# A change to a kernel

A Trainium2 kernel in raw Bass. Each change is traced through the code before it is run; then its result is given, and at the end why.

## The inputs

From the reference program:

~~~python
D_MODEL = 1024
BATCH = 1
SEQ = 128
DEPTH = 2
DEC_BATCH = 1
DEC_SEQ = 512
PAST_LEN = 128
GRID_W = 64
ROPE_BASE = 10000.0
NORM_EPS = 1e-6
NEG_INF = -1e30
QBLOCK = 128
N_BRANCH = 4
BRANCH_W = 256
RET_H = 4
RET_DK = 64
RET_DV = 64
RET_CHUNK = 128
WIN_HQ = 4
WIN_HKV = 2
WIN_HD = 64
WINDOW = 128
WIN_BLOCK = 128
DIFF_H = 4
DIFF_D = 32
DIFF_DV = 2 * DIFF_D
MLA_H = 4
MLA_NOPE = 64
MLA_ROPE = 32
MLA_V = 64
MLA_QRANK = 256
MLA_KVRANK = 128
D_FF = 2816
CONV_W = 3
IN_SPLITS = (RET_H * RET_DK, RET_H * RET_DK, RET_H * RET_DV, RET_H * RET_DV, WIN_HQ * WIN_HD, WIN_HKV * WIN_HD, WIN_HKV * WIN_HD, DIFF_H * 2 * DIFF_D, DIFF_H * 2 * DIFF_D, DIFF_H * DIFF_DV, MLA_QRANK, MLA_KVRANK, MLA_ROPE)
IN_WIDTH = sum(IN_SPLITS)
kernel_name = 'hybrid_diffusion_step'
~~~

The reference program's inputs, by name, type and shape:

~~~text
x_prompt: float32 [1, 128, 1024]
x_sample: float32 [1, 512, 1024]
state_ret: float32 [1, 2, 2, 4, 64, 64]
cache_win_k: float32 [1, 2, 128, 2, 64]
cache_win_v: float32 [1, 2, 128, 2, 64]
cache_diff_k: float32 [1, 2, 128, 4, 64]
cache_diff_v: float32 [1, 2, 128, 4, 64]
cache_mla_ckv: float32 [1, 2, 128, 128]
cache_mla_krope: float32 [1, 2, 128, 32]
c: float32 [1, 1024]
c_ctx: float32 [1024]
w_mod: float32 [2, 1024, 6144]
b_mod: float32 [2, 6144]
g_mix: float32 [2, 1024]
w_in: float32 [2, 1024, 2720]
ret_decay: float32 [2, 2, 4]
win_sink: float32 [2, 4]
diff_lambda: float32 [2, 4, 32]
g_diff: float32 [2, 64]
g_mla_q: float32 [2, 256]
w_mla_uq: float32 [2, 256, 384]
g_mla_kv: float32 [2, 128]
w_mla_ukv: float32 [2, 128, 512]
w_branch: float32 [2, 4, 256, 1024]
w_gate: float32 [2, 1024, 4096]
b_gate: float32 [2, 4096]
w_out: float32 [2, 1024, 1024]
g_ffn: float32 [2, 1024]
w_up: float32 [2, 1024, 5632]
b_up: float32 [2, 5632]
w_conv: float32 [2, 3, 5632]
b_conv: float32 [2, 5632]
w_down: float32 [2, 2816, 1024]
g_final: float32 [1024]
~~~

## The kernel

This version passes the check below. Parts that the changes do not touch are left out, as marked.

~~~python
import math
from contextlib import ExitStack
import numpy as np
import concourse.bass as bass
from concourse import mybir
F32 = mybir.dt.float32
F32R = mybir.dt.float32r
ACT = mybir.ActivationFunctionType
ALU = mybir.AluOpType
AX = mybir.AxisListType
P = 128
D = 1024
KD = D // P
DEPTH = 2
CTX = 128
LAT = 512
TOK = CTX + LAT
T = TOK // P
NL = LAT // P
HALF = TOK // 2
PAST = 128
KEYS = TOK + PAST
# ... lines 23 to 26 left out
FFT = D_FF // P
BW = 256
IN_W = 2720
NB = 4
SCALES = {1: 64 ** -0.5, 2: 32 ** -0.5, 3: 96 ** -0.5}
BANK = 512
PADDED = TOK + 2
# ... lines 34 to 39 left out
ACT_SLOTS = 10
# ... lines 41 to 55 left out
    at, where = 0, {}
    for name, n in CONST_COLS.items():
        where[name] = (at, n)
# ... lines 59 to 61 left out
    where, n = const_at()
# ... lines 63 to 88 left out
MOD_ORDER = [i for p in range(4) for i in (p, p + 4)] + list(range(8, 24))
PAIR_AT = {(g, dh, kh): 4 * g + 2 * dh + kh for g in range(2) for dh in range(2) for kh in range(2)}
def weight_units(li):
    mod = iter(MOD_ORDER[8 if li else 0:])
# ... lines 93 to 115 left out
PARTS = (slice(0, CUT), slice(CUT, TOK))
# ... lines 117 to 132 left out
HOME = unit_homes()
# ... lines 134 to 164 left out
N_MAPS, N_HEADS = len(MAPS), len(HEADS)
EARLY = 10
DIRECT_MOD = 14
def fill_order(br):
    n, at = br - 1, (8, 14, 18)[br - 1]
    gate = lambda c: ("gate", 16 * n + c)
    branch = lambda c: ("branch", 16 * n + c)
    mod, row = (lambda k: ("mod", at + k)), (lambda k: ("mod_row", at + k))
# ... lines 173 to 181 left out
    for k, where in enumerate((5, 13, 21, 29) if br == 2 else (5, 13, 21, 29, 35, 41)):
# ... lines 183 to 194 left out
FILL_BANK = {("gate", c): 7 for c in list(range(EARLY)) + [16]}
for br in (1, 2, 3):
    for q, item in enumerate(item for step in FILL[br] for item in step):
        FILL_BANK[item] = (7, 5)[(q + (br == 2)) % 2]
# ... lines 199 to 215 left out
def build(nc, a, outs):
    (y_prompt, y_sample, o_state, o_win_k, o_win_v, o_diff_k, o_diff_v, o_ckv, o_krope) = outs
    where, n_const = const_at()
    ctx = ExitStack()
    with ctx:
        slab = nc.alloc_sbuf_tensor("slab", [P, (nc.sbuf_usable_end - 1344) // 4], F32)
        top = [1536]
        def at(name, shape, dtype=F32, offset=None):
            size = int(np.prod(shape[1:])) * 4
            if offset is None:
                offset = top[0]
                top[0] += (size + 31) // 32 * 32
            assert offset + size <= nc.sbuf_usable_end - 64, (name, offset + size)
            return nc.alloc_sbuf_tensor_at(name, shape, dtype, offset=offset)
# ... lines 230 to 236 left out
        CONST = top[0]
# ... lines 238 to 243 left out
        mod = at("mod", [P, 48, 2])
# ... lines 245 to 258 left out
        g_mq = at("g_mq", [P, BW])
        g_mkv = at("g_mkv", [P, P])
        st5 = at("st5", [P, 4, 20])
        stat = at("stat", [P, 7, 8])
        eps_c = at("eps_c", [P, 1])
        token = at("token", [P, 1])
        BASE = (top[0] + 31) // 32 * 32
        Z0, Z1, TMP, PR, PTR, OR, FM, OTR = (BASE + b for b in (0, 10240, 20480, 26624, 36864, 41984, 47104, 69632))
        NT = BASE + 53760
        z = [at("z0", [P, T, 512], offset=Z0), at("z1", [P, T, 512], offset=Z1)]
        z5 = at("z5", [P, T, 160], offset=FM + 12288)
        sq_q = at("sq_q", [P, T, BW], offset=FM + 15488)
        z_mq = at("z_mq", [P, T, 384], offset=Z1)
        v_mla = at("v_mla", [P, T + 1, BW], offset=Z0 + T * 160 * 4)
        rope_tmp = {1: at("rope1", [P, NL, 384], offset=TMP), 2: at("rope2", [P, NL, 512], offset=PR),
                    3: at("rope3", [P, NL, 4, 32], offset=TMP), 4: at("rope4", [P, NL, 1, 32], offset=FM + 20608)}
        dprod = at("dprod", [P, 2, 32], offset=TMP + 4096)
        decay_f = at("decay_f", [P, 4, P], offset=TMP)
        decay_b = at("decay_b", [P, 4, P], offset=TMP + 2048)
        probs = at("probs", [P, 4, TOK], offset=PR)
        probs_x = at("probs_x", [P, 2, TOK], offset=FM + 15488)
        probs_t = at("probs_t", [P, 2, T, P], offset=PTR)
        probs_u = {br: at(f"probs_u{br}", [P, 2, T, P], offset=o) for br, o in ((1, FM + 11264), (2, Z0), (3, Z1))}
        o_sq = at("o_sq", [P, 2, TOK], offset=Z0 + 5120)
        o_rms = at("o_rms", [P, 2, TOK], offset=PTR)
# ... lines 284 to 286 left out
        ret_g = at("ret_g", [P, 2, TOK], offset=PTR)
        sq_kv = at("sq_kv", [P, T, P], offset=PTR)
        rqk = at("rqk", [P, 4, TOK], offset=FM)
        dmask = at("dmask", [P, 4, P], offset=FM + 10240)
        qdec = at("qdec", [P, 4, P], offset=FM + 12288)
        kd = at("kd", [P, 2, 8, 64], offset=FM + 14336)
        states = at("states", [P, 2, NL, 2, 64], offset=FM + 18432)
# ... lines 294 to 296 left out
        wq_t, wk_t = at("wq_t", [P, 2, TOK], offset=FM), at("wk_t", [P, 2, KEYS], offset=FM + 5120)
        dq_t, dk_t = at("dq_t", [P, 2, TOK], offset=FM), at("dk_t", [P, 2, KEYS], offset=FM + 5120)
        mq_t, mk_t = at("mq_t", [P, 4, TOK], offset=FM), at("mk_t", [P, 4, KEYS], offset=FM + 10240)
        cq_t, ckv_t = at("cq_t", [P, 2, TOK], offset=PR), at("ckv_t", [P, KEYS], offset=PR + 5120)
        o_t = [at("o_t0", [P, 2, TOK], offset=OTR), at("o_t1", [P, 2, TOK], offset=OR)]
        w_br = at("w_br", [P, 2, D], offset=OTR + 5120)
        gprod = at("gprod", [P, TOK], offset=OTR + 13312)
        rows = at("rows", [P, 4, P], offset=OTR + 17920)
        dlam = at("dlam", [P, 4, 32], offset=OTR + 19968)
        mod_row = at("mod_row", [P, 2, 256], offset=OTR + 17920)
        gs = at("gs", [P, 4, HALF], offset=TMP)
        mix_hi = at("mix_hi", [P, KD, TOK], F32R, offset=BASE)
        mix_lo = at("mix_lo", [P, KD, TOK], F32R, offset=BASE + 20480)
        sig = at("sig", [P, 2, TOK], offset=BASE + 57344)
        w_hi.append(at("w_hi_up", [P, 2048], F32R, offset=BASE + 40960))
        w_lo.append(at("w_lo_up", [P, 2048], F32R, offset=BASE + 49152))
        raw += [at(f"raw_early{i}", [P, 2048], offset=BASE + o) for i, o in enumerate((40960, 49152, 0, 8192))]
        o3_hi, o3_lo = at("o3_hi", [P, 2, TOK], F32R, offset=OTR), at("o3_lo", [P, 2, TOK], F32R, offset=OR)
        w3_hi, w3_lo = at("w3_hi", [P, 2, D], F32R, offset=BASE + 49152), at("w3_lo", [P, 2, D], F32R, offset=OTR + 5120)
        w2_hi = [at(f"w2_hi{i}", [P, 2, 256], F32R, offset=o) for i, o in
                 enumerate((CONST + 4 * where["mprev"][0], CONST + 4 * where["mprev"][0] + 2048, CONST + 4 * where["c16"][0], Z0))]
# ... lines 318 to 323 stand in the diff
        xn0 = at("xn0", [P, T, D], offset=BASE + 20480)
        xn = at("xn", [P, 2, D], offset=BASE + 57344)
        hn = at("hn", [P, 2, D], offset=BASE + 65536)
# ... lines 327 to 333 stand in the diff
        FB = BASE + 57344
        u_pad = at("u_pad", [P, 2, 2, UB], offset=FB)
        conv = at("conv", [P, 2, PADDED], offset=FB + 10304)
        usig = at("usig", [P, PADDED], offset=FB + 15456)
        act = at("act", [P, PADDED], offset=FB + 18048)
        y_tm = at("y_tm", [P, T, D], offset=BASE + 57344)
        g_fin = at("g_fin", [P, D], offset=H_HI)
        crow = at("crow", [16, P], offset=BASE + 16384)
        def c(name, lo=0, hi=None):
            s, n = where[name]
            return const[:, s + lo:s + (n if hi is None else hi)]
        ident = c("ident")
        ps = ctx.enter_context(nc.psum_tensor("ps", [P, 8 * BANK], F32))
        def state_of(r, n):
            return state0[:, r] if n == (0, NL - 1)[r] else states[:, r, n]
        def bank(b, lo=0, hi=BANK):
            return ps[:, b * BANK + lo:b * BANK + hi]
        def mod_col(i):
            return FILL_BANK[("mod", i)] * BANK
# ... lines 353 to 360 left out
        def row_cols(t):
            return slice(t * P, t * P + P)
# ... lines 363 to 366 left out
        BMOD, GMIX, GFFN, BGATE, BUP, BCONV, GDIFF, WCONV = 0, 48, 56, 64, 96, 140, 184, (185, 229, 273)
        class Signal:
            def __init__(self, name, per_layer=1):
                self.sem, self.per = ctx.enter_context(nc.semaphore(name)), per_layer
# ... lines 371 to 387 left out
        branch_loaded = Signal("branch_loaded", 16 * NB)
        x_stored, x_loaded = Signal("x_stored", 16), Signal("x_loaded", 16 * T)
        g_mm, g_out = Signal("gate_chunk_product", 48), Signal("gate_chunk_ready", 48)
        b_mm, b_read, acc_sum = Signal("branch_chunk_product", 48), Signal("branch_chunk_gated", 48), Signal("gated_sum", 32)
# ... lines 392 to 409 left out
        pv_mm, oev_done = Signal("pv_product", N_HEADS // 2), Signal("heads_out", 3 * T)
        prep_in, prep_act, prep_done = Signal("mla_sums", 2), Signal("mla_by_scalar", 4), Signal("mla_normed")
        MLA_ITEMS = 4 + 1 + T + 2 + 4 + (T + 1) + 4
        mla_mm, mla_done = Signal("mla_product", MLA_ITEMS), Signal("mla_ready", MLA_ITEMS)
        gate_mm, br_mm, gate_sig, gate_read = (Signal(n, 8) for n in ("gate_product", "branch_product", "gate_tanh", "gate_read"))
# ... lines 415 to 420 stand in the diff
        grow_t, grow_c, rows_saved, grow_in = Signal("gate_rows_turned"), Signal("gate_rows_copied"), Signal("gate_rows_saved", 16), Signal("gate_rows_loaded", 64)
        pads_done = Signal("pads_zeroed")
        up_mm, up_done = Signal("up_product", FFT), Signal("up_ready", FFT)
        cv_done, sg_done, af_done = Signal("conv_ready", FFT), Signal("mlp_sigmoid", FFT), Signal("mlp_product", FFT)
        ah_done, al_done = Signal("act_high", FFT), Signal("act_ready", FFT)
# ... lines 426 to 430 left out
        vstep, vstart = Signal("vector_step"), Signal("vector_start")
        def counts(li):
            def now(sig, k):
                assert k > 0
                return li * sig.per + k
# ... lines 436 to 442 left out
        def query(br, t, h, m):
            cols = slice(t * P, t * P + P)
# ... lines 445 to 484 left out
        TAIL = 6 * BANK + 256
# ... lines 486 to 650 left out
        def _(pe):
# ... lines 652 to 660 left out
            for li in range(DEPTH):
# ... lines 662 to 673 left out
                def product3(outs2, w_hl, w_at, x_hl, x_at, first, final):
                    for q, (wi, xi) in enumerate(((0, 0), (0, 1), (1, 0))):
                        for out, at_ in zip(outs2, x_at):
                            ins = mm(out, w_at(w_hl[wi]), at_(x_hl[xi]), start=first and q == 0, stop=final and q == 2)
                    return ins
# ... lines 679 to 740 left out
                def first_product(turns):
                    n = G_COLS[0][1]
                    w_hl = [None, None]
# ... lines 744 to 760 left out
                def in_product(g, between=None, behind=()):
                    n, base = G_COLS[g][1], Z_BASE[g]
                    for half in range(2):
                        if (g, half) == (0, 0):
                            pe.wait_ge(lo_vec.sem, 1)
                            w_hl = [w[part_slot(li, 0)][:].rearrange("p (k n) -> p k n", k=4) for w in (w_hi, w_lo)]
                        else:
                            w_hl = split_unit("in", (g, half))
# ... lines 769 to 816 left out
                def gate_chunk(q, ks=range(KD)):
                    n, m, half = chunk_at(q)
                    w_hl = split_unit("gate", (n, m // 2))
                    cols = slice(half * HALF, half * HALF + HALF)
                    for k in ks:
                        last = product3([bank(FILL_BANK[("gate", q)], 0, HALF)], w_hl, lambda w: w[:, k, m % 2 * P:(m % 2 + 1) * P], (h_hi[:, k, cols], h_lo[:, k, cols]),
                                        [lambda ap: ap], k == 0, k == KD - 1)
                    if KD - 1 in ks:
                        last.then_inc(g_mm.sem, 1)
# ... lines 826 to 846 stand in the diff
                        sig, count = left_bank(other)
                        pe.wait_ge(sig.sem, now(sig, count))
                    mod_form = mod_direct if item[0] == "mod" and item[1] >= DIRECT_MOD else mod_unit
                    {"gate": gate_chunk, "branch": branch_chunk, "mod": mod_form, "mod_row": mod_transpose}[item[0]](item[1], **part)
                def attention(br, ahead=None):
                    head0 = 4 * T * (br - 1)
                    for i in range(STEPS):
                        for a_ in range(0 if i == 0 else i + 2, min(i + 3, 4 * T), 2) if br == 1 and i % 2 == 0 else ():
# ... lines 855 to 858 left out
                            for col, k0, n in runs:
                                for odd in range(2):
                                    last = mm(bank(score_bank(a_ + odd), col, col + n), query(br, t, h + odd, 0), keys(br, h + odd, 0, k0, n),
# ... lines 862 to 890 left out
                        if LAG + 1 <= i <= 4 * T + LAG and (i - LAG) % 2 == 0:
# ... lines 892 to 894 left out
                            if h == 0 and a_:
                                pe.wait_ge(oev_done.sem, now(oev_done, T * (br - 1) + t))
# ... lines 897 to 904 left out
                        if LAG <= i < 4 * T + LAG:
# ... lines 906 to 914 left out
                            for j in range(nb):
                                at_ = ps[:, TAIL:TAIL + P] if j == 4 else bank(pt_bank(br, a_), j * P, j * P + P)
# ... lines 917 to 965 left out
                for i in range(T + 1):
# ... lines 967 to 985 left out
                    if i:
# ... lines 987 to 992 left out
                        at_ = lambda j, odd: ps[64 * odd:64 * odd + 64, (4 + t % 2) * BANK + j * P:(4 + t % 2) * BANK + (j + 1) * P]
# ... lines 994 to 1107 left out
                def gate_tile(m):
                    w_hl = split_unit("gate", (3, m // 2))
# ... lines 1110 to 1141 left out
                def out_sweep(dh, kh, tiles):
                    w_hl = split_unit("out", (dh, kh))
# ... lines 1144 to 1166 left out
                def up_tile(j):
                    w_hl = split_unit("up", j)
# ... lines 1169 to 1183 left out
                def first_up(j, tokens):
                    w_hl = split_unit("up", j)
                    cols = PARTS[tokens]
# ... lines 1187 to 1201 left out
                def down_sweep(g, dh, kh, tiles, ks=None):
# ... lines 1203 to 1205 left out
                    w_hl = split_unit("down", (g, dh, kh))
                    ups = min(FFT, j0 + nj + AHEAD)
                    for t in tiles:
# ... lines 1209 to 1212 left out
                            pe.wait_ge(down_read.sem, now(down_read, 2 * T * g + t + 1))
                        if kh == 0 and dh == 1 and t >= 3 and (g, 0, 1) in PAIR_AT and li + 1 < DEPTH:
                            sig, count = ahead_read(li + 1, PAIR_AT[g, 0, 1])
                            pe.wait_ge(sig.sem, count)
                            pe.wait_ge(mvec_done.sem, counts(li + 1)(mvec_done, 1))
                        at_ = slice(t * P + (t > 0), t * P + (t > 0) + P)
                        for k4 in ks:
                            k = kh * nk + k4
                            if dh == 0 and t == 0:
                                pe.wait_ge(al_done.sem, now(al_done, j0 + k + 1))
                            sl = (j0 + k) % ACT_SLOTS
                            for q, (xi, wi) in enumerate(((0, 0), (0, 1), (1, 0))):
                                last = mm(bank(b), (a_hi, a_lo)[xi][:, sl, at_], w_hl[wi][:, k4, :],
# ... lines 1226 to 1228 left out
                        elif kh == 0 and t == T - 1:
# ... lines 1230 to 1232 left out
                def turn_mod_vectors():
                    pe.wait_ge(rows_in.sem, counts(li + 1)(rows_in, 16 * N_ROWS))
                    tr(bank(7, 0, 64), rows[0:64, 0, :], ident[0:64, 0:64]).then_inc(mvec_t.sem, 1)
# ... lines 1236 to 1259 left out
        def _(sc):
# ... lines 1261 to 1271 left out
            for li in range(DEPTH):
# ... lines 1273 to 1275 left out
                def round_unit():
# ... lines 1277 to 1287 left out
                    act_(w_hi[part_slot(li, s)][:, 0:n], raw[HOME[u]][:, 0:n], ACT.Copy).then_inc(hi_done.sem, 1)
                def round_quarter(q):
# ... lines 1290 to 1297 left out
                    ins = act_(w_hi[part_slot(li, s)][:, q * n:(q + 1) * n], raw[HOME[u]][:, q * n:(q + 1) * n], ACT.Copy)
# ... lines 1299 to 1325 left out
                def row_modulated(which, t):
# ... lines 1327 to 1330 left out
                    for k in range(KD // 2):
                        src = bank(TURN_BANK[which][t][k // 4], k % 4 * P, k % 4 * P + P)
                        ins = act_(hn[:, t % 2, k * P:(k + 1) * P], src, ACT.Identity, scale=scl[:, i, k, w:w + 1], bias=mod[:, 24 * i + k, w:w + 1])
# ... lines 1334 to 1403 left out
                def take_gate(q):
                    n, m, half = chunk_at(q)
# ... lines 1406 to 1411 left out
                def attention(br):
                    head0 = 4 * T * (br - 1)
                    for i in range(STEPS):
# ... lines 1415 to 1430 left out
                        if LAG <= i < 4 * T + LAG:
# ... lines 1432 to 1442 left out
                            ins = act_(turned(a_).rearrange("p b q -> p (b q)")[:, 0:min(nk, BANK)], bank(pt_bank(br, a_), 0, min(nk, BANK)), ACT.Copy)
                            if nk > BANK:
                                ins = act_(turned(a_)[:, 4, :], ps[:, TAIL:TAIL + P], ACT.Copy)
# ... lines 1446 to 1498 left out
                for t in range(T):
# ... lines 1500 to 1505 left out
                    act_(o_t[0][:, :, t * P:(t + 1) * P], src, ACT.Copy).then_inc(ro_done.sem, 1)
                round_unit()
                sc.wait_ge(branch_loaded.sem, now(branch_loaded, 16))
                act_(w0_hi[:].rearrange("p k n -> p (k n)"), w_br[:].rearrange("p k n -> p (k n)"), ACT.Copy).then_inc(w0_high.sem, 1)
# ... lines 1510 to 1517 left out
                for r in range(3):
                    sc.wait_ge(qk_mm.sem, now(qk_mm, r + 1))
                    if r == 2:
                        for half_ in range(2):
                            for g in range(2):
                                ins = act_(wk_t[64 * half_:64 * half_ + 64, g, :], ps[64 * g:64 * g + 64, 2 * BANK:2 * BANK + KEYS], ACT.Copy)
                        ins.then_inc(qk_done.sem, 1)
                    else:
                        act_(wq_t[:, r, :], bank((4, 0)[r], 0, TOK), ACT.Copy).then_inc(qk_done.sem, 1)
                take_gate(9)
# ... lines 1528 to 1533 stand in the diff
                sc.wait_ge(z_done.sem, now(z_done, 4 * T))
                store(o_diff_k[0, one].rearrange("l p h d -> p (l h d)"), z[0][:, 0, 256:512])
# ... lines 1536 to 1549 left out
                for r in range(4):
                    sc.wait_ge(qk_mm.sem, now(qk_mm, 3 + r + 1))
                    if r >= 2:
                        act_(dk_t[:, r - 2, :], bank((2, 4)[r - 2], 0, KEYS), ACT.Copy).then_inc(qk_done.sem, 1)
                    else:
                        act_(dq_t[:, r, :], bank((4, 0)[r], 0, TOK), ACT.Copy).then_inc(qk_done.sem, 1)
# ... lines 1556 to 1563 left out
                def take(dst, rows_, n, src=None):
# ... lines 1565 to 1567 left out
                    act_(dst, ps[0:rows_, b * BANK:b * BANK + n] if src is None else src(b), ACT.Copy).then_inc(mla_done.sem, 1)
# ... lines 1569 to 1595 left out
                def mix_high(m):
                    sc.wait_ge(mix_acc.sem, now(mix_acc, m + 1))
                    act_(mix_hi[:, m, :], acc[:, m, :], ACT.Copy, scale=0.5).then_inc(mix_h.sem, 1)
                def load_x(t):
                    sc.wait_ge(mix_done.sem, now(mix_done, -(-(t + 1) * D // TOK)))
# ... lines 1601 to 1610 left out
                sc.wait_ge(oev_done.sem, now(oev_done, 3 * T))
                act_(o3_hi[:].rearrange("p k n -> p (k n)"), o_t[1][:].rearrange("p k n -> p (k n)"), ACT.Copy).then_inc(o3_high.sem, 1)
                gate_tanh(0)
                sc.wait_ge(branch_loaded.sem, now(branch_loaded, 16 * NB))
                act_(w3_hi[:].rearrange("p k n -> p (k n)"), w_br[:].rearrange("p k n -> p (k n)"), ACT.Copy).then_inc(w3_high.sem, 1)
                sc.wait_ge(grow_t.sem, now(grow_t, 1))
                act_(gate_row[0:KD, :], ps[0:KD, 7 * BANK:8 * BANK], ACT.Copy).then_inc(grow_c.sem, 1)
# ... lines 1618 to 1641 left out
                for kind, j in MLP:
                    if kind == "up":
# ... lines 1644 to 1647 left out
                        for part in range(2):
                            bias = vcol[:, BUP + FFT * part + j:BUP + FFT * part + j + 1]
                            u = u_pad[:, j % 2, part, :]
                            edge, b0, b1 = (CUT, s4 + part, s4 + part + 2) if j < 2 else (HALF, s4 + 2 * part, s4 + 2 * part + 1)
                            for d0, b, c0, n in ((1, b0, 0, CTX), (2 + CTX, b0, CTX, edge - CTX), (2 + edge, b1, 0, TOK - edge)):
                                ins = act_(u[:, d0:d0 + n], bank(b, c0, c0 + n), ACT.Identity, bias=bias)
                        ins.then_inc(up_done.sem, 1)
                    if nxt[0] < N_SPLIT and (kind, j) != ("up", 0):
                        round_unit()
                    if kind == "up":
                        sc.wait_ge(cv_done.sem, now(cv_done, j + 1))
                        if j:
                            sc.wait_ge(af_done.sem, now(af_done, j))
                        act_(usig[:], conv[:, 1, :], ACT.Sigmoid).then_inc(sg_done.sem, 1)
                        sc.wait_ge(af_done.sem, now(af_done, j + 1))
                        if j >= ACT_SLOTS:
                            before = next(g_ for g_, (a0, n_) in enumerate(UP_GROUPS) if a0 <= j - ACT_SLOTS < a0 + n_)
                            sc.wait_ge(down_mm.sem, now(down_mm, 2 * T * (before + 1)))
                        act_(a_hi[:, j % ACT_SLOTS, :], act[:], ACT.Copy).then_inc(ah_done.sem, 1)
                assert nxt[0] == N_SPLIT
                root_table()
                sc.wait_ge(cache_out.sem, now(cache_out, 16 * 10))
            for t in range(T - 1):
                row_rms("end", t, y_tm[:, t, :])
                if t == 0:
# ... lines 1673 to 1681 left out
        def _(ve):
            V = nc.vector
            tt, ts, stt = V.tensor_tensor, V.tensor_scalar, V.scalar_tensor_tensor
            V.memset(ones[:], 1.0).then_inc(made.sem, 1)
            V.memset(eps_c[:], EPS).then_inc(made.sem, 1)
            V.memset(lam_init[:], LAM0).then_inc(made.sem, 1)
            V.memset(cond_c[:], 0.0).then_inc(made.sem, 1)
            ve.wait_ge(made.sem, 4)
            ve.wait_ge(cond_t.sem, 1)
            V.tensor_copy(cond[:], bank(7, 0, 16)).then_inc(cond_raw.sem, 1)
# ... lines 1692 to 1696 left out
            V.tensor_copy(cond_c[:, :, 2:4], cond_k).then_inc(cond_done.sem, 1)
            step = Steps()
            def take_vectors(li):
                ve.wait_ge(vec_t.sem, counts(li)(vec_t, 1))
                V.tensor_copy(vcol[:], bank(7 if li else 6, 0, 317)).then_inc(vec_done.sem, 1)
# ... lines 1702 to 1704 left out
            def row_rstd(n, t):
                ve.wait_ge(rms_done.sem, n)
                V.reciprocal(st5[:, 1, t:t + 1], st5[:, 0, t:t + 1]).then_inc(rstd_done.sem, 1)
            for li in range(DEPTH):
                now = counts(li)
                def take_mod(i):
                    ve.wait_ge(mod_t.sem, now(mod_t, i - 7))
                    c0 = mod_t_col(i)
                    tt(mod[:, 2 * i:2 * i + 2, :], ps[:, c0:c0 + 4].rearrange("p (m w) -> p m w", m=2),
                       vcol[:, BMOD + 2 * i:BMOD + 2 * i + 2].unsqueeze(2).to_broadcast([P, 2, 2]), ALU.add).then_inc(mod_done.sem, 1)
                def take_direct(i):
                    ve.wait_ge(mod_mm.sem, now(mod_mm, i + 1))
                    V.transpose(mod_turned[:, 0:2, :].rearrange("p b r -> p (b r)"), ps[:, mod_col(i):mod_col(i) + 64]).then_inc(vstep.sem, 1)
                    ve.wait_ge(vstep.sem, step())
                    tt(mod[:, 2 * i:2 * i + 2, :], mod_turned[:, 0:2, 0:2],
                       vcol[:, BMOD + 2 * i:BMOD + 2 * i + 2].unsqueeze(2).to_broadcast([P, 2, 2]), ALU.add).then_inc(mod_done.sem, 1)
                def take_ahead(n):
                    ve.wait_ge(mvec_done.sem, li + 2)
                    ve.wait_ge(mod_mm.sem, counts(li + 1)(mod_mm, n + 1))
                    c0, i, half = ahead_col(n), MOD_ORDER[n], slice(2 * (n % 2), 2 * (n % 2) + 2)
                    V.transpose(mod_turned[:, half, :].rearrange("p b r -> p (b r)"), ps[:, c0:c0 + 64]).then_inc(vstep.sem, 1)
                    ve.wait_ge(vstep.sem, step())
                    sig, count = ahead_read(li + 1, n)
                    tt(mod[:, 2 * i:2 * i + 2, :], mod_turned[:, half, 0:2],
# ... lines 1729 to 1733 left out
                def take_pair(p):
# ... lines 1735 to 1737 left out
                    V.transpose(mod_turned[:].rearrange("p b r -> p (b r)"), ps[:, c0:c0 + P]).then_inc(vstep.sem, 1)
                    ve.wait_ge(vstep.sem, step())
                    for second in range(2):
                        i = p + 4 * second
                        ins = tt(mod[:, 2 * i:2 * i + 2, :], mod_turned[:, 2 * second:2 * second + 2, 0:2],
                                 mcol[:, 2 * i:2 * i + 2].unsqueeze(2).to_broadcast([P, 2, 2]), ALU.add)
                    ins.then_inc(mod_done.sem, 1)
# ... lines 1745 to 1750 left out
                def channel_modulated(k):
                    ve.wait_ge(turn_mm.sem, k + 1)
                    for w, c0, c1 in WHOLE:
                        ins = ts(t1[:, k % 2, c0:c1], bank(5, c0, c1), scl[:, 0, k, w:w + 1], mod[:, k, w:w + 1], ALU.mult, ALU.add)
                    ins.then_inc(t1_done.sem, 1)
                def channel_low(k):
                    ve.wait_ge(hh_done.sem, k + 1)
                    tt(h_lo[:, k, :], t1[:, k % 2, :], h_hi[:, k, :].bitcast(F32), ALU.subtract).then_inc(h_done.sem, 1)
                def row_modulated(layer, which, t):
# ... lines 1760 to 1763 left out
                    for k in range(KD // 2, KD):
                        src = bank(TURN_BANK[which][t][k // 4], k % 4 * P, k % 4 * P + P)
                        ins = ts(hn[:, t % 2, k * P:(k + 1) * P], src, scl[:, i, k, w:w + 1], mod[:, 24 * i + k, w:w + 1], ALU.mult, ALU.add)
                    ins.then_inc(t1_done.sem, 1)
# ... lines 1768 to 1841 left out
                def rope(zv, n, w, cos, sin, tmp, ready):
                    cosv = cos.rearrange("p (t c) -> p t c", t=NL)
                    sinv = sin.rearrange("p (t c) -> p t c", t=NL)
                    for t in range(NL):
                        ready(t + 1)
                        for i in range(4):
                            lo, other = i * w, (i ^ 1) * w
                            ins = tt(tmp[:, t, :, lo:lo + w], zv[:, t, :, other:other + w],
# ... lines 1850 to 1854 left out
                        ins = tt(zv[:, t], zv[:, t], tmp[:, t], ALU.add)
                    return ins
                def take_branch(q):
                    n, m, half = chunk_at(q)
# ... lines 1859 to 1862 left out
                        stt(to, to, 1.0, bank(FILL_BANK[("branch", q)], 0, HALF), ALU.add, ALU.mult).then_inc(b_read.sem, 1)
                    else:
                        part = gprod[:, half * HALF:(half + 1) * HALF]
                        stt(part, gs[:, q % 4, :], 1.0, bank(FILL_BANK[("branch", q)], 0, HALF), ALU.add, ALU.mult).then_inc(b_read.sem, 1)
# ... lines 1867 to 1984 left out
                def centre(ap, n):
# ... lines 1986 to 1989 left out
                    tt(ap, ap, st5[:, 1, 0:n].unsqueeze(2).to_broadcast([P, n, 64]), ALU.subtract).then_inc(vc_done.sem, 1)
# ... lines 1991 to 2010 left out
                V.tensor_copy(state_c[:].rearrange("p c d -> p (c d)"), bank(4, 0, 256)).then_inc(st_out.sem, 1)
                for r in range(2):
                    for n in (range(1, NL) if r == 0 else range(NL - 2, -1, -1)):
                        before, t = (n - 1, n) if r == 0 else (n + 1, n + 2)
                        for j in range(2):
                            ins = stt(states[:, r, n, j, :], state_of(r, before)[:, j, :], cdec[:, 2 * r + j:2 * r + j + 1],
                                      u_at(t, r)[:, j, :], ALU.mult, ALU.add)
                        if r == 1 and n == 0:
                            ins.then_inc(s_done.sem, 1)
                        else:
                            ins.then_inc(vstep.sem, 1)
# ... lines 2022 to 2035 left out
                def widen(rec):
                    V.reciprocal(st5[:, 3, :], st5[:, 2, :]).then_inc(vstep.sem, 1)
                    ve.wait_ge(vstep.sem, step())
                    return V.tensor_copy(rec[:].rearrange("p a j d -> p (a j) d"), st5[:, 3, :].unsqueeze(2).to_broadcast([P, 4 * T, 64]))
                flat = lambda ap: ap.rearrange("p k n -> p (k n)")
                ve.wait_ge(w0_high.sem, now(w0_high, 1))
                tt(flat(w3_lo[:]), flat(w_br[:]), flat(w0_hi[:]).bitcast(F32), ALU.subtract).then_inc(w0_done.sem, 1)
                ve.wait_ge(rv_act.sem, now(rv_act, 1))
                widen(ret_rec).then_inc(rx_done.sem, 1)
                for c2 in range(2):
                    ve.wait_ge(rx_mm.sem, now(rx_mm, c2 + 1))
                    tt(ret_g[:, c2, :], ret_g[:, c2, :], bank(5, 0, TOK), ALU.mult).then_inc(rx_read.sem, 1)
                    ve.wait_ge(rx_read.sem, now(rx_read, c2 + 1))
                    stt(o_t[0][:, c2, :], o_t[0][:, c2, :], 0.5, ret_g[:, c2, :], ALU.mult, ALU.mult).then_inc(ret_o.sem, 1)
                rope(z[0][:, 1:T, 0:384].rearrange("p t (n c) -> p t n c", c=64), 6, 16, c("c16"), c("s16"),
                     rope_tmp[1][:].rearrange("p t (n c) -> p t n c", c=64),
                     lambda t: ve.wait_ge(z_done.sem, now(z_done, 2 * T + t + 1))).then_inc(rope_done.sem, 1)
                ve.wait_ge(ret_o.sem, now(ret_o, 2))
                V.tensor_copy(flat(o0_hi[:]), flat(o_t[0][:])).then_inc(o0_high.sem, 1)
# ... lines 2055 to 2060 stand in the diff
                ve.wait_ge(prep_act.sem, now(prep_act, 1))
                V.tensor_reduce(st5[:, 0, 0:T], sq_q[:], AX.X, ALU.add).then_inc(prep_in.sem, 1)
                low_weights(("gate", (1, 0)), 1024, 2048, li)
                ve.wait_ge(prep_act.sem, now(prep_act, 2))
                V.reciprocal(st5[:, 0, 0:T], st5[:, 1, 0:T]).then_inc(vstep.sem, 1)
# ... lines 2066 to 2071 left out
                V.tensor_reduce(st5[:, 0, T:2 * T], sq_kv[:], AX.X, ALU.add).then_inc(prep_in.sem, 1)
# ... lines 2073 to 2075 left out
                V.reciprocal(st5[:, 0, T:2 * T], st5[:, 1, T:2 * T]).then_inc(vstep.sem, 1)
# ... lines 2077 to 2081 left out
                ve.wait_ge(branch_loaded.sem, now(branch_loaded, 48))
                for i in range(4):
                    ins = V.tensor_copy(w2_hi[i][:], w_br[:, :, 256 * i:256 * i + 256])
                ins.then_inc(w2_high.sem, 1)
# ... lines 2086 to 2090 left out
                for c2 in range(2):
                    ve.wait_ge(mla_done.sem, now(mla_done, 5 + T + c2 + 1))
                    stt(o_t[0][:, c2, :], o_t[0][:, c2, :], vcol[:, GDIFF:GDIFF + 1], o_rms[:, c2, :], ALU.mult, ALU.mult).then_inc(diff_o.sem, 1)
                ve.wait_ge(w2_high.sem, now(w2_high, 1))
                for i in range(4):
                    cols = slice(256 * i, 256 * i + 256)
                    ins = tt(w3_lo[:, :, cols], w_br[:, :, cols], w2_hi[i][:].bitcast(F32), ALU.subtract)
                ins.then_inc(w2_done.sem, 1)
                ve.wait_ge(mla_mm.sem, now(mla_mm, MLA_ITEMS))
                ve.wait_ge(diff_o.sem, now(diff_o, 2))
                V.tensor_copy(o2_hi[:].rearrange("p k n -> p (k n)"), o_t[0][:].rearrange("p k n -> p (k n)")).then_inc(o2_high.sem, 1)
                ve.wait_ge(o2_high.sem, now(o2_high, 1))
                tt(o2_lo[:].rearrange("p k n -> p (k n)"), o_t[0][:].rearrange("p k n -> p (k n)"), o2_hi[:].rearrange("p k n -> p (k n)").bitcast(F32), ALU.subtract)\
                    .then_inc(o2_done.sem, 1)
# ... lines 2105 to 2114 left out
                for m in range(KD):
# ... lines 2116 to 2121 left out
                    stt(mix_lo[:, m, :], acc[:, m, :], 0.5, mix_hi[:, m, :].bitcast(F32), ALU.mult, ALU.subtract).then_inc(mix_done.sem, 1)
                ve.wait_ge(x_loaded.sem, now(x_loaded, 16 * T))
                ve.wait_ge(grow_in.sem, now(grow_in, 32))
                def add_rows(t, dh, parts, gated, done, n):
                    cols = slice(dh * BANK, dh * BANK + BANK)
                    tt(parts[:, n % 2, :], bank(ROW_BANK[dh][t]), grow[:, min(t, 1), cols], ALU.mult).then_inc(gated.sem, 1)
                    ve.wait_ge(gated.sem, now(gated, n))
                    tt(x[:, t, cols], x[:, t, cols], parts[:, n % 2, :], ALU.add).then_inc(done.sem, 1)
# ... lines 2130 to 2138 left out
                for col, n in ((0, 1), (1 + CTX, 1), (UB - 2, 2)):
                    ins = V.memset(u_pad[:, :, :, col:col + n], 0.0)
                ins.then_inc(pads_done.sem, 1)
                def conv_tile(j):
                    ve.wait_ge(up_done.sem, now(up_done, j + 1))
                    for part in range(2):
                        col = lambda b0: vcol[:, b0 + FFT * part + j:b0 + FFT * part + j + 1]
                        u, cv = u_pad[:, j % 2, part, :], conv[:, part, :]
                        ts(cv, u[:, 0:PADDED], col(WCONV[0]), col(BCONV), ALU.mult, ALU.add).then_inc(vstep.sem, 1)
                        ve.wait_ge(vstep.sem, step())
                        stt(cv, u[:, 1:1 + PADDED], col(WCONV[1]), cv, ALU.mult, ALU.add).then_inc(vstep.sem, 1)
                        ve.wait_ge(vstep.sem, step())
                        ins = stt(cv, u[:, 2:2 + PADDED], col(WCONV[2]), cv, ALU.mult, ALU.add)
                        if part == 0:
                            ins.then_inc(vstep.sem, 1)
                            ve.wait_ge(vstep.sem, step())
                    ins.then_inc(cv_done.sem, 1)
                    ve.wait_ge(cv_done.sem, now(cv_done, j + 1))
                    ve.wait_ge(sg_done.sem, now(sg_done, j + 1))
                    tt(act[:], conv[:, 1, :], usig[:], ALU.mult).then_inc(vstep.sem, 1)
                    ve.wait_ge(vstep.sem, step())
                    tt(act[:], act[:], conv[:, 0, :], ALU.mult).then_inc(af_done.sem, 1)
                    ve.wait_ge(ah_done.sem, now(ah_done, j + 1))
                    tt(a_lo[:, j % ACT_SLOTS, :], act[:], a_hi[:, j % ACT_SLOTS, :].bitcast(F32), ALU.subtract).then_inc(al_done.sem, 1)
                def take_down(g, dh, t):
                    n = 2 * T * g + T * dh + t + 1
                    ve.wait_ge(down_mm.sem, now(down_mm, n))
                    add_rows(t, dh, part_down, down_read, x_down, n)
                def take_mod_vectors():
                    ve.wait_ge(mvec_t.sem, 1)
                    V.tensor_copy(mcol[:], bank(7, 0, 64)).then_inc(mvec_done.sem, 1)
# ... lines 2170 to 2187 left out
            def y_rows(t):
                ve.wait_ge(rstd_done.sem, ROW_BASE[li, "end"] + t + 1)
                for half in range(2 if t == T - 1 else 0):
                    cols = slice(half * BANK, half * BANK + BANK)
                    stt(y_tm[:, t, cols], x[:, t, cols], st5[:, 1, t:t + 1], g_fin[:, cols], ALU.mult, ALU.mult).then_inc(y_done.sem, 1)
# ... lines 2193 to 2230 left out
~~~

## The check

Each version is built for the chip and then run in the instruction-level simulator with its race detector on. The run must end, and the outputs must be finite and agree with the reference within bounds. A version can fail by a data race, a semaphore race, a deadlock, NaN or inf, wrong values, a read of memory that it has not written, or a refusal by the build. The simulator fills memory that was never written with NaN and refuses most reads of bytes that still belong to an earlier tile.

## Change 1, to the kernel above

~~~diff
--- before.py
+++ after.py
@@ -318,6 +318,10 @@
         o2_hi, o2_lo = at("o2_hi", [P, 2, TOK], F32R, offset=Z1 + 5120), at("o2_lo", [P, 2, TOK], F32R, offset=OTR)
         w0_hi = at("w0_hi", [P, 2, D], F32R, offset=Z1)
         o0_hi, o0_lo = at("o0_hi", [P, 2, TOK], F32R, offset=FM + 16384), at("o0_lo", [P, 2, TOK], F32R, offset=OTR)
+        o1_hi, o1_lo = at("o1_hi", [P, 2, TOK], F32R, offset=CONST + 4 * where["mprev"][0]), at("o1_lo", [P, 2, TOK], F32R, offset=OR)
+        w1_hi = [at("w1_hi", [P, 2, 512], F32R, offset=OTR + 16128)]
+        w1_hi += [at(f"w1_hi{m}", [P, 2, P], F32R, offset=o) for m, o in
+                  ((4, TMP + 5120), (5, FM + 11264), (6, FM + 21120), (7, CONST + 4 * where["s16"][0]))]
         x_saved = nc.dram_tensor("x_saved", [P, T, D], F32).ap()
         gate_rows = nc.dram_tensor("gate_rows", [DEPTH, 2, 2, D], F32).ap()
         t1 = at("t1", [P, 2, TOK], offset=NT + 5120)
@@ -327,7 +331,7 @@
         part_out = at("part_out", [P, 2, BANK], offset=BASE + 73728)
         part_down = at("part_down", [P, 2, BANK], offset=BASE + 51392)
         grow = at("grow", [P, 2, D], offset=BASE + 77984)
-        mod_turned = at("mod_turned", [P, 4, 32], offset=BASE + 86208)
+        mod_turned = at("mod_turned", [P, 4, 32], offset=BASE + 85504)
         gate_row = at("gate_row", [P, BANK], offset=BASE + 85504)
         a_hi = at("a_hi", [P, ACT_SLOTS, PADDED], F32R, offset=BASE)
         a_lo = at("a_lo", [P, ACT_SLOTS, PADDED], F32R, offset=BASE + 25696)
@@ -415,6 +419,7 @@
         o3_high, o3_done, w3_high, w3_done = (Signal(n) for n in ("last_heads_high", "last_heads_ready", "last_branch_high", "last_branch_ready"))
         w2_high, w2_done, o2_high, o2_done = (Signal(n) for n in ("third_branch_high", "third_branch_ready", "third_heads_high", "third_heads_ready"))
         w0_high, w0_done, o0_high, o0_done = (Signal(n) for n in ("first_branch_high", "first_branch_ready", "first_heads_high", "first_heads_ready"))
+        w1_high, w1_done, o1_high, o1_done = (Signal(n) for n in ("second_branch_high", "second_branch_ready", "second_heads_high", "second_heads_ready"))
         tables_back = Signal("tables_loaded_again")
         mix_acc, mix_h, mix_done = Signal("mixed_sum", 8), Signal("mixed_high", 8), Signal("mixed_ready", 8)
         out_mm, out_half, out_read, x_out = Signal("out_product", 2 * T), Signal("out_first_half", 2), Signal("out_gated", 2 * T), Signal("x_after_mixers", 2 * T)
@@ -826,21 +831,19 @@
                 def branch_chunk(q):
                     n, m, half = chunk_at(q)
                     cols = slice(half * HALF, (half + 1) * HALF)
-                    if n != 1:
-                        for done in ((w0_done, o0_done), None, (w2_done, o2_done))[n]:
-                            pe.wait_ge(done.sem, now(done, 1))
-                        high = (w0_hi[:, :, m * P:(m + 1) * P], None, w2_hi[m // 2][:, :, m % 2 * P:(m % 2 + 1) * P])[n]
-                        w_hl = [high, w3_lo[:, :, m * P:(m + 1) * P]]
-                        o_hl = ((o0_hi, o0_lo), None, (o2_hi, o2_lo))[n]
-                        for k in range(2):
-                            last = product3([bank(FILL_BANK[("branch", q)], 0, HALF)], w_hl, lambda w: w[:, k], [o[:, k, cols] for o in o_hl],
-                                            [lambda ap: ap], k == 0, k == 1)
-                        last.then_inc(b_mm.sem, 1)
-                        return
-                    pe.wait_ge(branch_loaded.sem, now(branch_loaded, 16 * (n + 1)))
+                    for done in ((w0_done, o0_done), (w1_done, o1_done), (w2_done, o2_done))[n]:
+                        pe.wait_ge(done.sem, now(done, 1))
+                    if n == 0:
+                        high = w0_hi[:, :, m * P:(m + 1) * P]
+                    elif n == 1:
+                        high = w1_hi[0][:, :, m * P:(m + 1) * P] if m < 4 else w1_hi[m - 3][:]
+                    else:
+                        high = w2_hi[m // 2][:, :, m % 2 * P:(m % 2 + 1) * P]
+                    w_hl = [high, w3_lo[:, :, m * P:(m + 1) * P]]
+                    o_hl = ((o0_hi, o0_lo), (o1_hi, o1_lo), (o2_hi, o2_lo))[n]
                     for k in range(2):
-                        last = mm(bank(FILL_BANK[("branch", q)], 0, HALF), w_br[:, k, m * P:(m + 1) * P], o_t[n % 2][:, k, half * HALF:(half + 1) * HALF],
-                                  start=k == 0, stop=k == 1)
+                        last = product3([bank(FILL_BANK[("branch", q)], 0, HALF)], w_hl, lambda w: w[:, k], [o[:, k, cols] for o in o_hl],
+                                        [lambda ap: ap], k == 0, k == 1)
                     last.then_inc(b_mm.sem, 1)
                 def fill(item, **part):
                     for other in ahead_on_bank(item):
@@ -1528,6 +1531,8 @@
                 sc.wait_ge(cache_out.sem, now(cache_out, 16 * 6))
                 attention(1)
                 load_branch(1)
+                sc.wait_ge(oev_done.sem, now(oev_done, T))
+                act_(o1_hi[:].rearrange("p k n -> p (k n)"), o_t[1][:].rearrange("p k n -> p (k n)"), ACT.Copy).then_inc(o1_high.sem, 1)
                 round_unit()
                 take_z(3)
                 round_unit()
@@ -2055,6 +2060,17 @@
                 ve.wait_ge(o0_high.sem, now(o0_high, 1))
                 tt(flat(o0_lo[:]), flat(o_t[0][:]), flat(o0_hi[:]).bitcast(F32), ALU.subtract).then_inc(o0_done.sem, 1)
                 attention(1)
+                ve.wait_ge(o1_high.sem, now(o1_high, 1))
+                tt(flat(o1_lo[:]), flat(o_t[1][:]), flat(o1_hi[:]).bitcast(F32), ALU.subtract).then_inc(o1_done.sem, 1)
+                ve.wait_ge(branch_loaded.sem, now(branch_loaded, 32))
+                pieces = [(w1_hi[0], slice(0, 512))] + [(w1_hi[m - 3], slice(m * P, (m + 1) * P)) for m in range(4, KD)]
+                for high, cols in pieces:
+                    ins = V.tensor_copy(high[:], w_br[:, :, cols])
+                ins.then_inc(w1_high.sem, 1)
+                ve.wait_ge(w1_high.sem, now(w1_high, 1))
+                for high, cols in pieces:
+                    ins = tt(w3_lo[:, :, cols], w_br[:, :, cols], high[:].bitcast(F32), ALU.subtract)
+                ins.then_inc(w1_done.sem, 1)
                 rope(z[0][:, 1:T, :].rearrange("p t (n c) -> p t n c", c=32), 16, 8, c("c8"), c("s8"),
                      rope_tmp[2][:].rearrange("p t (n c) -> p t n c", c=32),
                      lambda t: ve.wait_ge(z_done.sem, now(z_done, 3 * T + t + 1))).then_inc(rope_done.sem, 1)
~~~

### Trace

1. The hunks, in order.
 - Allocation: `o1_hi` at `mprev` (5120 bytes), `o1_lo` at `OR`, `w1_hi[0]` at `OTR + 16128` (4096 bytes), and four 1024-byte pieces at `TMP + 5120`, `FM + 11264`, `FM + 21120` and `s16`.
 - `mod_turned` moves from `BASE + 86208` to `BASE + 85504`.
 - Four new signals.
 - PE `branch_chunk`: the n = 1 path becomes three-term and waits on `w1_done` and `o1_done`; its wait on `branch_loaded` goes.
 - ScalarE: a wait on `oev_done` T, then a copy into `o1_hi`.
 - VectorE, after `attention(1)`: writes of `o1_lo`, the `w1_hi` pieces and `w3_lo`.

2. The new pieces around FM and TMP. `TMP + 5120` is BASE+25600..26624; `gs` takes 4·320·4 = 5120 bytes from TMP and stops at 25600, and PR begins at 26624. `FM + 11264`: `dk_t` is FM+5120 plus 2·768·4 = 6144, so it ends at 11264. `z5` begins at FM+12288, and the piece ends there. `probs_u[1]` does start at FM+11264, but `attention(1)` has finished with it: the new ScalarE copy waits for `oev_done` T, and VectorE waits for `o1_high` first. `FM + 21120`: `rope4` is FM+20608 plus 512, ending exactly at 21120; the piece ends at 22144, inside FM's 22528. These three fit to the byte against the later users of that region.

3. `o1_lo` on `OR`. `o_t[1]` is also at `OR`, with the same shape. The `tt` into `o1_lo` reads `o_t[1]` element by element at the address it writes, in fp32. ScalarE must have read it first: `ve.wait_ge(o1_high.sem, now(o1_high, 1))` gives that. Operand legality is that of `o0_lo` on `OTR`: fp32 inputs, an F32R output, all in SBUF from partition 0.

4. `w3_lo` under the PE. Could VectorE overwrite `w3_lo` while n = 0 chunks still read it? The n = 0 chunks are fills of attention 1 (`n, at = br - 1`), and `take_branch` on VectorE consumes them. Its waits and its place in `attention(1)` are in left-out lines, so that order is not fully visible. Within the new block, `w1_high` is waited for before the subtraction, and the last copy's increment follows the earlier copies in VectorE's strict FIFO. PE starts n = 1 after `w1_done` and `o1_done`; `w1_done` covers the removed `branch_loaded` wait, because VectorE itself waits for 32.

5. `o1_hi` against branch 2. It covers `mprev` to +5120, and `w2_hi[0]`, `w2_hi[1]` cover its first 4096 bytes. VectorE writes `w2_hi` after `branch_loaded` 48. Whether that load waits for the last n = 1 product is in a left-out line, as are the const column widths and the reload behind `tables_back`. No finding rests on those.

6. `w1_hi[0]` against neighbours. OTR is BASE+69632, so the piece is BASE+85760..89856. `gprod` ends at OTR+13312+2560 = BASE+85504. `mod_turned` now is BASE+85504..86016, sharing 85760..86016 with the piece. `take_direct` writes only `mod_turned[:, 0:2, :]`, 64 columns, 256 bytes, ending at 85760. So a direct modulation in attention 2 stays clear of the weights. `mod_row` (OTR+17920) shares bytes with the piece as well; modulations numbered from `DIRECT_MOD` = 14 go direct, and br = 2 starts at 14, so the row form belongs to br = 1.

7. `mod_turned` at its new place against the rest. `grow` is `[P, 2, D]` at BASE+77984: 2·1024·4 = 8192 bytes, ending at 86176. The old place, 86208, lay just past that end. The new place, 85504..86016, lies inside it. Does `grow` hold live data when `mod_turned` is written? (85504 − 77984)/4 = 1880, so `mod_turned` covers `grow[:, 1, 856:984]`.

8. Following the users. `add_rows` multiplies by `grow[:, min(t, 1), cols]`; `take_down` calls it for every g, dh, t, with no fresh copy of `grow` in its printed lines. For t ≥ 1 and dh = 1 it reads `grow[:, 1, 512:1024]`, which contains 856..983. `take_ahead(n)` in layer 0 writes `mod_turned[:, half, :]`: n even gives columns 856..919, n odd gives 920..983.

9. Is `take_ahead` perhaps after the last `take_down`? PE's `down_sweep` decides. At `kh == 0 and dh == 1 and t >= 3`, with `(g, 0, 1) in PAIR_AT`, it waits for `ahead_read(li + 1, PAIR_AT[g, 0, 1])`. For g = 0 that is n = 1. The signal named by `ahead_read` is taken in `take_ahead` together with the `tt` that follows the transpose. So VectorE has run `V.transpose(mod_turned[:, 2:4, :], ...)` before PE produces the g = 0, dh = 1, t = 3 rows. `take_down(0, 1, 3)` then reads `grow[:, 1, 920:984]` holding transposed PSUM contents instead of the MLP gate. The same happens for t = 4, for g = 1 and for every later group.

10. What values follow? The transpose fills all 64 columns on 128 partitions with modulation products and whatever else that PSUM region holds. They multiply the down products and are added into `x` for the four latent tiles, or some of them, in layer 0. Layer 1 and the outputs carry that on. PSUM there has been used by earlier products, so finite junk is likelier than NaN.

11. Could it be a race first? The transpose and the later `tt` are both on VectorE, with `ve.wait_ge(vstep.sem, step())` between. The DMA that fills `grow` for the MLP could be unordered against the first `take_ahead` if VectorE waits for the second half of `grow_in` only later. That wait is in left-out lines, so a race is possible but not shown. `gate_row` at 85504 also lies in `grow`, but it is saved before `grow` is loaded from `gate_rows`.

12. Weighing. The added three-term path for branch 1 is tightly placed and its printed waits hold. The move of `mod_turned` into the tail of `grow` breaks layer 0's MLP residual on every schedule, since PE's own wait forces the overwrite ahead of the read. The forecast is wrong finite values, with a race on the `grow` load as the runner-up.

Verdict before the run: it gives wrong values (chance of passing: 5 in 100).

### Result

The version read memory that it had not written, or went out of bounds.

~~~text
RuntimeError: Attempt to read data for sbuf tensor grow_171 (id: 129) accessed memory that's potentially conflicting with
  - mod_turned_172 (line 229, 
~~~

## Trying a fix

Steps 7 to 9 found it: `grow_171` is read where `mod_turned_172` lies, at BASE+85504..86016; the message is cut after line 229. The MLP needs 86208 again, while attention 2 needs bytes below `w1_hi[0]`, so `take_direct` gets its own 256-byte tile.

~~~diff
--- before.py
+++ after.py
@@ -332,5 +332,6 @@
         part_down = at("part_down", [P, 2, BANK], offset=BASE + 51392)
         grow = at("grow", [P, 2, D], offset=BASE + 77984)
-        mod_turned = at("mod_turned", [P, 4, 32], offset=BASE + 85504)
+        mod_turned = at("mod_turned", [P, 4, 32], offset=BASE + 86208)
+        direct_turned = at("direct_turned", [P, 2, 32], offset=BASE + 85504)
         gate_row = at("gate_row", [P, BANK], offset=BASE + 85504)
         a_hi = at("a_hi", [P, ACT_SLOTS, PADDED], F32R, offset=BASE)
@@ -1720,7 +1721,7 @@
                 def take_direct(i):
                     ve.wait_ge(mod_mm.sem, now(mod_mm, i + 1))
-                    V.transpose(mod_turned[:, 0:2, :].rearrange("p b r -> p (b r)"), ps[:, mod_col(i):mod_col(i) + 64]).then_inc(vstep.sem, 1)
+                    V.transpose(direct_turned[:].rearrange("p b r -> p (b r)"), ps[:, mod_col(i):mod_col(i) + 64]).then_inc(vstep.sem, 1)
                     ve.wait_ge(vstep.sem, step())
-                    tt(mod[:, 2 * i:2 * i + 2, :], mod_turned[:, 0:2, 0:2],
+                    tt(mod[:, 2 * i:2 * i + 2, :], direct_turned[:, :, 0:2],
                        vcol[:, BMOD + 2 * i:BMOD + 2 * i + 2].unsqueeze(2).to_broadcast([P, 2, 2]), ALU.add).then_inc(mod_done.sem, 1)
                 def take_ahead(n):
~~~

`take_ahead` writes 86208..86720, beyond `grow`'s end at 86176, and `w1_hi[0]` is by then spent. `take_direct` writes 85504..85760, between `gprod` and `w1_hi[0]`; `grow` and `gate_row` are likely filled only after the last direct modulation. No bytes are added at the top. The remaining risk is a fault hidden until now, above all `o1_hi` or the `s16` piece over constants whose reload is left out. Passing is likelier than not. Chance of passing: 80 in 100.

The patched version passed the check.

The run confirms the repair on the simulator; the patched version was not run on a chip. The patch cures the fault and keeps branch 1's three-term path; no wait is added. `direct_turned` still shares BASE+85504..85760 with `grow` and `gate_row`. That they are filled later was a guess at left-out lines, and the pass only agrees with it. The restored `mod_turned` lies within `w1_hi[0]`; that `w1_hi[0]` is spent when `take_ahead` writes also rests on calls that are left out. The feared fault at `o1_hi` or `s16` did not show.

## Why change 1 failed

By the check's own text, the simulator refuses most reads of bytes that still belong to an earlier tile. Before the change, the scratch tile began 32 bytes beyond the gate tensor's end, so no modulation ahead of its layer could reach the gates. By the code, a chip would multiply by the overwritten gates and give wrong sums; not run.

The trace in hindsight. Step 10 followed the data as a chip would and did not ask what the checker does at the read; whether "finite junk is likelier than NaN" holds was not tested. By the code, `take_ahead` had last written these bytes under another tensor's name, so the run stops at the read, before any value reaches the comparison. Step 12 should have forecast that refusal instead of wrong finite values.

The possible race of step 11 was not reported. That step also says that `gate_row` lies in `grow`; only the first 672 of its 2048 bytes do. In the patched version `take_ahead` no longer writes inside `grow`.

Steps 2 and 6 also left neighbours out. `o0_hi` spans FM+16384..21504 and shares 384 bytes with the piece at `FM + 21120`. `mk_t` spans FM+10240..22528 and covers both FM pieces. `rows` at `OTR + 17920` lies within `w1_hi[0]`, and `dlam` at `OTR + 19968` shares 256 bytes with it. "These three fit to the byte" was thus too broad. The patched version keeps these overlaps and passes; the order that separates them rests at least partly on left-out lines.

To carry over. When a scratch tensor is moved to a hand-set offset, compare its byte range with every tensor live at any of its uses. If another tensor's read follows the overwrite, with no new write of those bytes through that tensor between, forecast this simulator's refusal of that read, as of most such reads, before wrong values.
